# A change to a kernel

A Trainium2 kernel in raw Bass. Each change is traced through the code before it is run; then its result is given, and at the end why.

## The inputs

From the reference program:

~~~python
D_MODEL = 1024
BATCH = 1
SEQ = 128
DEPTH = 2
DEC_BATCH = 1
DEC_SEQ = 512
PAST_LEN = 128
GRID_W = 64
EPS = 1e-6
MIX_WIDTH = D_MODEL
POOL_WIDTH = D_MODEL // 4
POOL_GROUPS = 4
POOL_GROUP_DIM = POOL_WIDTH // POOL_GROUPS
POOL_WINDOWS = (2, 4, 8, 16)
GLA_HEADS = 4
GLA_DV = 64
GLA_DK = 32
GLA_WIDTH = GLA_HEADS * GLA_DV
GLA_GATE_RANK = 16
GLA_GATE_TAU = 16.0
GLA_CHUNK = 64
ATTN_HEADS = 8
ATTN_KV_HEADS = 2
ATTN_GROUP = ATTN_HEADS // ATTN_KV_HEADS
HEAD_DIM = 64
ATTN_WIDTH = ATTN_HEADS * HEAD_DIM
WINDOW = 128
ATTN_BLOCK = 128
ROPE_THETA = 10000.0
NEG_INF = -1e30
PEER_HEADS = 8
PEER_N_KEYS = 128
PEER_N_EXPERTS = PEER_N_KEYS * PEER_N_KEYS
PEER_QUERY_DIM = 128
PEER_TOPK = 16
PEER_TOKEN_BLOCK = 128
IN_SIZES = (POOL_WIDTH, GLA_HEADS * GLA_DK, GLA_HEADS * GLA_DK, GLA_WIDTH, GLA_WIDTH, GLA_GATE_RANK, GLA_GATE_RANK, ATTN_HEADS * HEAD_DIM, ATTN_KV_HEADS * HEAD_DIM, ATTN_KV_HEADS * HEAD_DIM)
IN_WIDTH = 1824
~~~

## The kernel

This version passes the check below. Parts that the changes do not touch are left out, as marked.

~~~python
import numpy as np
import concourse.bass as bass
from concourse import mybir
F32 = mybir.dt.float32
BF16 = mybir.dt.bfloat16
U32 = mybir.dt.uint32
ALU = mybir.AluOpType
ACT = mybir.ActivationFunctionType
AX = mybir.AxisListType.X
P = 128
D = 1024
DEPTH = 2
KT = D // P
NB = 5
# ... lines 15 to 28 left out
DB = (2, 3, 4)
ORDER = DB + GB
NG = len(GB) * P
ND = len(DB) * P
# ... lines 33 to 40 left out
NCAND = sum(n * m for _, n, m in PAIRS)
# ... lines 42 to 46 left out
def build(nc, a, out, depth=DEPTH):
# ... lines 48 to 57 left out
    proj = sb("proj", 10176)
    modbc = sb("modbc", 8 * D)
    arena = sb("arena", 16 * D)
# ... lines 61 to 76 left out
    ps = nc.alloc_psum_tensor("ps", [P, 8, 512], F32)
# ... lines 78 to 80 left out
    x_d = nc.dram_tensor("x_d", (len(DB), P, D), F32, kind="Internal").ap()
    gmat_d = nc.dram_tensor("gmat_d", (ND // CHUNK, P, NKEY, CHUNK), F32, kind="Internal").ap()
    def region(base, off, *dims):
        n = int(np.prod(dims))
        v = base[:, off:off + n]
        names = [f"d{i}" for i in range(len(dims))]
        if len(dims) > 1:
            v = v.rearrange("p (" + " ".join(names) + ") -> p " + " ".join(names), **dict(zip(names[1:], dims[1:])))
        return v
# ... lines 90 to 95 left out
    mb = modbc[:, :].rearrange("p (v m d) -> p v m d", v=2, m=4)
# ... lines 97 to 99 left out
    poolT = region(proj, 0, 2, PADW)
    gqT = region(proj, 1344, T)
    gkT = region(proj, 1984, T)
    gzT = region(proj, 2624, T)
    aqT = region(proj, 3264, 4, T)
    akT = region(proj, 5824, 7, P)
    gv = region(proj, 6720, NB, 256)
    gg = region(proj, 8000, NB, 256)
    av = region(proj, 9280, 7, P)
# ... lines 109 to 112 left out
    mixT = hT
# ... lines 114 to 140 left out
    g_mm, g_out, g_sent = sem("g_mm"), sem("g_out"), [sem("g_sent0"), sem("g_sent1")]
    ut_mm, ut_gelu, ut_gated, vt_mm = sem("ut_mm"), sem("ut_gelu"), sem("ut_gated"), sem("vt_mm")
    routed, row_used = sem("routed"), sem("row_used")
    wo_mm, x_ready, sums_ready, xn_ready = sem("wo_mm"), sem("x_ready"), sem("sums_ready"), sem("xn_ready")
    tr_done, hT_ready, q_mm, q_out = sem("tr_done"), sem("hT_ready"), sem("q_mm"), sem("q_out")
# ... lines 146 to 163 left out
    with nc.Block() as block:
        @block.sync
        def _(sp):
# ... lines 167 to 174 left out
        def _(dve):
# ... lines 176 to 187 left out
    silu = region(modbc, 0, 2, D)
    ada_junk = region(modbc, 2 * D, D)
    ada = region(modbc, 3 * D, ADA_RING, D)
# ... lines 191 to 207 left out
    with nc.Block() as block:
        @block.sync
        def _(sp):
            sp.dma_start(proj[:, 0:2 * D], bass.AP(tensor=a["c_rows"].tensor, offset=0, ap=[[0, P], [1, 2 * D]])).then_inc(loaded, 16)
# ... lines 212 to 216 left out
            sp.dma_start(silu_d, modbc[0:1, 0:2 * D]).then_inc(stored, 16)
            sp.wait_ge(stored, 16)
        @block.scalar
        def _(act):
            for at, wt, n in ((0, w_a, A_W), (A_W, w_b, B_W)):
                act.dma_start(wt, a["w_in"][0, :, at:at + n].rearrange("(k p) n -> p k n", p=P)).then_inc(win_landed, 16)
            act.wait_ge(loaded, 16)
            act.activation(modbc[:, 0:2 * D], proj[:, 0:2 * D], ACT.Exp, scale=-1.0).then_inc(ev["a_done"], 1)
            act.wait_ge(win_landed, 32)
        @block.vector
        def _(dve):
            c = Chain(dve, dve_step)
            dve.wait_ge(ev["a_done"], 1)
            rows2 = modbc[:, 0:2 * D]
            c.link(dve.tensor_scalar(rows2, rows2, 1.0, None, ALU.add))
            c.link(dve.reciprocal(rows2, rows2))
            dve.tensor_tensor(rows2, rows2, proj[:, 0:2 * D], ALU.mult).then_inc(ev["b_done"], 1)
# ... lines 234 to 241 left out
    for l in range(depth):
# ... lines 243 to 259 left out
        EARLY_UNITS = UNITS.index("kc") + 1
# ... lines 261 to 263 left out
        ACT_AT = {n: sum(BY_ACT[m] for m in UNITS[:i + 1]) for i, n in enumerate(UNITS)}
        DVE_AT = {n: sum(BY_DVE[m] for m in UNITS[:i + 1]) for i, n in enumerate(UNITS)}
# ... lines 266 to 296 left out
        cF, eB = region(modbc, 0, NB, P), region(modbc, T, NB, P)
        laF, laB = region(modbc, 2 * T, T), region(modbc, 3 * T, T)
        l1w = region(modbc, 4 * T, 2, T)
        tB, totF = region(modbc, 6 * T, 8), region(modbc, 6 * T + 8, 8)
        gnorm, bdm = region(modbc, 6 * T + 16, 256), region(modbc, 6 * T + 272, 256)
        ssg, msg, yg, zg = (region(modbc, 6 * T + 528 + i * 20, 20) for i in range(4))
        oS, oQ = region(modbc, 2 * T, NB, 256), region(modbc, 0, NB, 256)
        sg = region(modbc, 4 * T, NB, 256)
        prob = [region(modbc, 4448 + i * 512, 4, P) for i in range(3)] + [region(x, 672, 4, P)]
        probT = [region(modbc, 5984 + i * 512, 4, P) for i in range(4)]
        NP_ = len(prob)
        S = region(rows, 0, 10, 256)
# ... lines 309 to 334 left out
        with nc.Block() as block:
            @block.sync
            def _(sp):
                if l > 0:
                    sp.dma_start(xs_d.rearrange("b p d -> p b d"), xb).then_inc(x_spilled, 16)
                    for at, wt, n in ((0, w_a, A_W), (A_W, w_b, B_W)):
                        sp.dma_start(wt, a["w_in"][l, :, at:at + n].rearrange("(k p) n -> p k n", p=P)).then_inc(win_landed, 16)
# ... lines 342 to 378 left out
                sp.dma_start(xb[:, DB[0]:NB], x_src[DB[0]:NB].rearrange("b p d -> p b d")).then_inc(x_landed, 16)
# ... lines 380 to 384 left out
            def _(pool):
                pool.memset(proj[:, 0:2 * PADW], 0.0).then_inc(pads_ready, 1)
# ... lines 387 to 423 left out
            def _(pe):
# ... lines 425 to 484 left out
                def scores(p):
                    j, b = pairs_[p]
                    if p == 0:
                        pe.wait_ge(u_act, ACT_AT["av"])
                        pe.wait_ge(u_dve, DVE_AT["sw3"])
                    for g in range(2):
                        i = 2 * p + g
                        r = slice(64 * g, 64 * g + 64)
                        q = aqT[r, j, b * P:(b + 1) * P]
                        if i >= 2:
                            pe.wait_ge(p_ready, i - 1)
                        for n, (kt, mk) in enumerate(keys[b]):
                            dst = ps[:, g, n * P:(n + 1) * P]
                            k = ckT[r] if kt == CACHE else akT[r, kt]
                            mm = pe.matmul(dst, q, k, start=True, stop=mk is None)
                            if mk is not None:
                                mm = pe.matmul(dst, identb[:, :], amask[:, mk * P:(mk + 1) * P], start=False, stop=True)
                        mm.then_inc(s_done, 1)
# ... lines 503 to 512 left out
                def values(p):
                    j, b = pairs_[p]
                    if p >= 2:
                        pe.wait_ge(yt_sb, p - 1)
                    for g in range(2):
                        i = 2 * p + g
                        pe.wait_ge(pt_sb, i + 1)
                        for n, (kt, mk) in enumerate(keys[b]):
                            vv = cvr if kt == CACHE else av[:, kt]
                            mm = pe.matmul(ps[:, 4 + p % 2, g * HD:(g + 1) * HD], probT[i % 4][:, n], vv[:, g * HD:(g + 1) * HD],
                                           start=(n == 0), stop=(n == len(keys[b]) - 1))
                    mm.then_inc(av_done, 1)
# ... lines 525 to 579 left out
                def filler(n):
                    if n == "gz":
                        columns(n, w_b, 0, 32)
                    elif n == "gq":
                        columns(n, w_b, 32, P)
                    elif n == "gk":
                        columns(n, w_b, 32 + P, P)
                    elif n in ("p0", "p1"):
                        columns(n, w_b, 32 + 2 * P + int(n[1]) * P, P)
                    elif n[:2] == "gv":
                        gla_values(n)
                    elif n[:3] == "log":
                        decay_logits(n)
                    elif n[:4] == "conv":
                        pool_map(n)
                    elif n == "mod":
                        turn_mod()
                    else:
                        turn_gla(n)
# ... lines 599 to 626 left out
                for s in range(PSTEPS):
                    if s < NPAIR:
                        scores(s)
                    if s in SLOT1:
                        filler(SLOT1[s])
# ... lines 632 to 639 left out
                    if 2 <= s <= NPAIR + 1:
                        values(s - 2)
                    if s >= 3:
                        turn_y(s - 3)
                    if s in SLOT2:
                        filler(SLOT2[s])
# ... lines 646 to 653 left out
            def _(act):
# ... lines 655 to 657 left out
                def evac(n):
# ... lines 659 to 664 left out
                    elif n[:2] == "gv":
# ... lines 666 to 668 left out
                    elif n[:4] == "conv":
                        t = int(n[4])
                        act.activation(mixT[:, t, P:T], ps[:, 6, :], ACT.Identity, scale=pscale[:, t:t + 1]).then_inc(u_act, 1)
                    elif n[:2] == "gt":
                        act.activation(mixT[:, 2 + int(n[2]), P:T], ps[:, 6, :], ACT.Copy).then_inc(u_act, 1)
# ... lines 674 to 676 left out
                def exps(p):
                    j, b = pairs_[p]
                    w = len(keys[b]) * P
                    act.wait_ge(n_ready, 2 * p + 2)
                    for g in range(2):
                        i = 2 * p + g
                        if i >= NP_:
                            act.wait_ge(pt_done, i - NP_ + 1)
                        act.activation(prob[i % NP_][:, 0:len(keys[b])].rearrange("p n q -> p (n q)"), ps[:, g, 0:w], ACT.Exp,
                                       bias=ngm[:, i:i + 1], scale=HD ** -0.5, accum_out=den[:, i:i + 1]).then_inc(p_ready, 1)
                    act.activation(es[:, 2 * p:2 * p + 2], es[:, 2 * p:2 * p + 2], ACT.Exp).then_inc(es_ready, 1)
                def copy_y(p):
# ... lines 689 to 692 left out
                    else:
                        act.wait_ge(u_mm, AT["gv4"] + 1)
                        dst = mixT[:, 4 + j, b * P:(b + 1) * P]
                    act.activation(dst, ps[:, 4 + p % 2, P:2 * P], ACT.Copy).then_inc(yt_sb, 1)
                def gla_part(s):
# ... lines 698 to 720 left out
                    if s == 10:
                        act.wait_ge(yt_sb, NB)
                        act.activation(mixT[:, 4, :], ytmp, ACT.Copy).then_inc(y_moved, 1)
# ... lines 724 to 738 left out
                for s in range(PSTEPS):
                    if s < NPAIR:
                        exps(s)
# ... lines 742 to 747 left out
            def _(dve):
# ... lines 749 to 756 left out
                def evac(n):
# ... lines 758 to 771 left out
                    elif n == "av":
                        dve.tensor_copy(av[:, 5], ps[:, banks(n)[1], 0:P]).then_inc(u_dve, 1)
                    elif n == "kc":
                        dve.tensor_copy(kcb, ps[:, bk, 0:P]).then_inc(u_dve, 1)
                    elif n[:3] == "log":
# ... lines 777 to 779 left out
                    elif n[:4] == "conv":
                        t = int(n[4])
                        dve.tensor_scalar(mixT[:, t, 0:P], ps[:, 7, 0:P], pscale[:, t:t + 1], None, ALU.mult).then_inc(u_dve, 1)
                    elif n == "mod":
                        dve.tensor_copy(modt[0:2 * NMOD], ps[0:2 * NMOD, 6, 0:P]).then_inc(u_dve, 1)
                    elif n[:2] == "gt":
                        dve.tensor_copy(mixT[:, 2 + int(n[2]), 0:P], ps[:, 7, 0:P]).then_inc(u_dve, 1)
# ... lines 787 to 823 left out
                def refs(dst, cc, w, at):
                    n = T // w
                    v = lambda q: q.rearrange("p b (g w) -> p (b g) w", w=w)
                    return dve.tensor_tensor(v(dst), v(cc), v(cc)[:, :, at:at + 1].to_broadcast([P, n, w]), ALU.subtract)
# ... lines 828 to 954 left out
                    if s == KT0_STEP:
                        keys_out(0)
                    if KT0_STEP < s <= KT0_STEP + 2:
                        state_out(2 * (s - KT0_STEP) - 1)
                    if SC0_STEP <= s < SC0_STEP + NB:
                        chunk_probs(s - SC0_STEP)
                    gla_part(s)
                    if 1 <= s <= NPAIR:
                        copy_probs(s - 1)
                    if 2 <= s <= NPAIR + 1:
                        norm(s - 2)
        barrier()
# ... lines 967 to 975 stand in the diff
        sc2 = region(proj, 5120, R2, NKEY)
        hot = region(proj, 5120, HOTH, TOPK, NCAND)
        cand2 = region(proj, 5120, PH, NCAND)
        cand = region(proj, 7168, PH, NCAND)
        cidx = region(proj, 7568, PH, NCAND)
        ijU = region(proj, 7168, 2, SLOTS).bitcast(U32)
        ijF = region(proj, 7424, 2, SLOTS)
        topv = region(proj, 7968, PH, TOPK)
        posF = region(proj, 8096, PH, TOPK)
        eF = region(proj, 8224, PH, TOPK)
        zs = region(proj, 8352, PH)
        rz = region(proj, 8360, PH)
        siF = region(proj, 8368, R2, TOPK)
        siU = region(proj, 8624, R2, TOPK).bitcast(U32)
        posU = region(proj, 8624, PH, TOPK).bitcast(U32)
# ... lines 991 to 997 stand in the diff
        bring = region(x, (DB[0] + 1) * D, B_TOK, NKEY)
        staged = region(arena, 0, 2, NKEY, CHUNK)
        gring = region(arena, 0, GR, ND // CHUNK, JGRP, CHUNK)
        vtab = region(arena, GR * JGRP * ND, VR, D)
        utab = region(arena, 8192, UR, KT, P)
        wT = [region(arena, 11264 + q * ND, ND) for q in range(13)] + [region(rows, NG * KT + q * ND, ND) for q in range(8)]
# ... lines 1004 to 1010 stand in the diff
            late_junk = region(proj, 6 * D, D)
            late_ada = [region(proj, q * D, D) for q in (7, 8)]
            late_silu = [modbc[:, q:q + D] for q in (3 * D, 7 * D)]
        else:
            ring += [region(proj, q * D, D) for q in range(5, 9)] + [modbc[:, q:q + D] for q in (3 * D, 7 * D)]
        A_FROM = 6
        RING = len(ring)
        ysum = [hT[:, :, q * P:(q + 1) * P] for q in range(2)]
        tab_u, tab_v = a["peer_u"], a["peer_v"]
        Y_BANKS = (0, 1, 4, 5, 6, 7)
        ROUNDS = [("u", 0), ("u", 1), ("v", 0), ("v", 1)]
# ... lines 1022 to 1029 stand in the diff
        def slot(at):
            return at % EARLY if at < FIRST else (EARLY + at - FIRST) % RING
        slots = [slot(at) for at in range(NROWS)]
        before = [max([p for p in range(at) if slots[p] == slots[at]], default=None) for at in range(NROWS)]
        def landings(at):
            return 16 * (landed_before[slots[at]] + slots[:at].count(slots[at]) + 1)
        def rows_upto(j):
            return min(NROWS, (9 * (j + 1) + 1) // 2 if j < JBLK - U_AHEAD else 450 + (9 * (j - JBLK + U_AHEAD + 1) + 3) // 4)
        GELU_AT = [min(j for j in range(JBLK) if rows_upto(j) >= SLOTS * (b + 1)) for b in range(len(GB))]
        def act_marks(n):
            return n % 2 == 0
        def sc_row(r):
            return scH[r // PH][:, r % PH]
        with nc.Block() as block:
            @block.sync
            def _(sp):
# ... lines 1046 to 1064 left out
                def mod_rows(dst_m, src_m, n):
                    src = bass.AP(tensor=modrow_d.tensor, offset=l * 12 * D + src_m * D, ap=[[0, P], [6 * D, 2], [1, n * D]])
                    dst = modbc[:, :].rearrange("p (v n) -> p v n", v=2)[:, :, dst_m * D:(dst_m + n) * D]
# ... lines 1068 to 1076 left out
                sp.dma_start(xb[:, 0:DB[0]], (a["x"] if l == 0 else xs_d)[0:DB[0]].rearrange("b p d -> p b d")).then_inc(x_landed, 16)
                sp.dma_start(skT, a["skT"][l]).then_inc(sk_landed, 16)
                for i, b in enumerate(DB):
                    sp.wait_ge(x_ready, i + 1)
                    sp.dma_start(x_d[i], xb[:, b]).then_inc(x_kept, 16)
                sp.wait_ge(x_ready, NB)
                mod_rows(G1, 5, 1).then_inc(g2_landed, 16)
                sp.wait_ge(q_mm, NQ)
                for j in range(U_HEAD + UR):
# ... lines 1086 to 1091 left out
                for j in range(U_HEAD + UR, U_AHEAD + UR):
                    load_u(j)
                    if j - U_HEAD - UR + 1 < VR:
                        load_g(j - U_HEAD - UR + 1)
                        load_v(j - U_HEAD - UR + 1)
                for j in range(JBLK):
                    load_u(U_AHEAD + UR + j)
# ... lines 1099 to 1110 left out
                    if U_AHEAD + j == JBLK:
                        sp.wait_ge(x_kept, 16 * len(DB))
# ... lines 1113 to 1115 left out
            def _(pool):
                for n in range(ND // 4):
                    if act_marks(n):
                        continue
                    d, q = n // (P // 4), n % (P // 4)
                    if n < A_GRP:
                        pool.wait_ge(x_kept, 16 * len(DB))
                    pool.wait_ge(tr_out, d + 1)
                    if n >= A_GRP:
                        pool.wait_ge(g_mm, n - A_GRP + 1)
                    for t in range(4):
                        pool.tensor_scalar(agrp[n % A_GRP][:, t], iota128[:, :], ijgT[:, d % 2, 0, 4 * q + t:4 * q + t + 1], 0.0,
                                           ALU.add, ALU.is_equal).then_inc(p_made, 1)
                pool.wait_ge(sc_mm, NB)
                pool.wait_ge(routed, 1)
                for at in range(NROWS):
# ... lines 1132 to 1138 stand in the diff
                    if before[at] is not None:
                        pool.wait_ge(row_used, before[at] + 1)
                    pool.indirect_dma_start(ring[slots[at]], None, tab, bass.IndirectOffsetOnAxis(
                        ap=eidx[:, b * SLOTS + q:b * SLOTS + q + 1], axis=0)).then_inc(row_landed[slots[at]], 16)
            @block.vector
            def _(dve):
                c = Chain(dve, dve_step)
                def residual(i):
                    b = WO[i]
                    v = min(b, 1)
                    if i == 0:
                        dve.wait_ge(loaded, 16)
# ... lines 1151 to 1157 stand in the diff
                    b = WO[i]
                    dve.wait_ge(sums_ready, i + 1)
                    dve.tensor_scalar(col(ms, b), col(ss, b), 1.0 / D, EPS, ALU.mult, ALU.add).then_inc(ms_made, 1)
                def normed(i):
                    b = WO[i]
                    v = min(b, 1)
                    m, y, z = col(ms, b), col(yy, b), col(zz, b)
                    dve.wait_ge(ms_made, i + 1)
                    dve.wait_ge(root_made, i + 1)
                    c.link(dve.tensor_tensor(z, y, y, ALU.mult))
                    c.link(dve.tensor_tensor(z, z, m, ALU.mult))
                    c.link(dve.tensor_scalar(z, z, -0.5, 1.5, ALU.mult, ALU.add))
                    c.link(dve.tensor_tensor(y, y, z, ALU.mult))
                    if b in DB:
                        dve.tensor_scalar(rb[:, b], xb[:, b], y, None, ALU.mult).then_inc(xn_ready, 1)
                        return
                    c.link(dve.scalar_tensor_tensor(out=rb[:, b], in0=xb[:, b], scalar=y, in1=mb[:, v, A2],
                                                    op0=ALU.mult, op1=ALU.mult))
                    dve.tensor_tensor(rb[:, b], rb[:, b], mb[:, v, SH2], ALU.add).then_inc(xn_ready, 1)
                def pairs():
                    c.link(dve.tensor_copy(siF, siU))
                    c.link(dve.tensor_scalar(siF[:, PH:R2], siF[:, PH:R2], float(NKEY), None, ALU.mult))
                    for lst, dst in ((sv, cand), (siF, cidx)):
                        at = 0
                        for i0, ni, nj in PAIRS:
                            c.done(dve.tensor_tensor(
                                dst[:, :, at:at + ni * nj].rearrange("p h (i j) -> p h i j", j=nj),
                                lst[:, 0:PH, i0:i0 + ni].unsqueeze(3).to_broadcast([P, PH, ni, nj]),
                                lst[:, PH:R2, 0:nj].unsqueeze(2).to_broadcast([P, PH, ni, nj]), ALU.add))
                            at += ni * nj
# ... lines 1188 to 1201 left out
                def gated(k, b):
                    if b in DB:
# ... lines 1204 to 1213 left out
                    if b in DB:
# ... lines 1215 to 1220 left out
                def route(k, step):
# ... lines 1222 to 1227 left out
                    elif step == 1:
                        strike(range(0, PH))
                    elif step == 2:
                        strike(range(PH, R2))
                        dve.sem_inc(sc_read, 1)
                    elif step == 3:
# ... lines 1234 to 1236 left out
                    elif step == 4:
# ... lines 1238 to 1240 left out
                        if 1 <= k <= len(DB):
                            dve.wait_ge(tr_mm, k)
                        pairs()
                    elif step == 5:
# ... lines 1245 to 1251 left out
                    elif step == 6:
# ... lines 1253 to 1259 left out
                    elif step == 7:
                        experts(0)
                        experts(HOTH)
                    elif step == 8:
# ... lines 1264 to 1268 left out
                def scatter_rows(d, step):
                    if step == 0:
                        dve.wait_ge(tr_out, d + 1)
                        dve.wait_ge(x_kept, 16 * len(DB))
                    for t in range(16 * step, 16 * step + 16):
                        n = d * P + t
                        if n >= B_TOK and t % 4 == 0:
                            dve.wait_ge(g_mm, (n - B_TOK) // 4 + 1)
                        dve.tensor_scalar(bring[:, n % B_TOK], iota128[:, :], ijgT[:, d % 2, 1, t:t + 1],
                                          ijgT[:, d % 2, 2, t:t + 1], ALU.is_equal, ALU.mult).then_inc(b_made, 1)
                residual(0)
                mean(0)
                normed(0)
                residual(1)
                mean(1)
# ... lines 1284 to 1310 stand in the diff
                    kind, b = ROUNDS[at // SLOTS]
                    row = ring[slots[at]]
                    dve.wait_ge(row_landed[slots[at]], landings(at))
                    if kind == "u":
                        dve.tensor_tensor_reduce(out=row, in0=row, in1=rb[:, b], scale=1.0, scalar=0.0, op0=ALU.mult, op1=ALU.add,
                                                 accum_out=dots[:, b, q:q + 1]).then_inc(row_used, 1)
                        return
                    row = row.rearrange("p (k t) -> p k t", k=KT)
                    if q == 0:
                        dve.wait_ge(gelu_ready, b + 1)
                        c.link(dve.tensor_tensor(coef[:, b], dots[:, b], gates[:, b * SLOTS:(b + 1) * SLOTS], ALU.mult))
                    if q < 2:
                        dve.tensor_scalar(ysum[q], row, coef[:, b, q:q + 1], None, ALU.mult).then_inc(row_used, 1)
                    else:
                        dve.wait_ge(row_used, at - 1)
                        dve.scalar_tensor_tensor(out=ysum[q % 2], in0=row, scalar=coef[:, b, q:q + 1],
                                                 in1=ysum[q % 2], op0=ALU.mult, op1=ALU.add).then_inc(row_used, 1)
                def row_end(at):
                    q = at % SLOTS
                    kind, b = ROUNDS[at // SLOTS]
                    if q < SLOTS - 1:
                        return
                    dve.wait_ge(row_used, at + 1)
# ... lines 1334 to 1345 left out
                for j in range(JBLK):
# ... lines 1347 to 1349 left out
                    w = wT[j % CR].rearrange("p (c t) -> p c t", t=CHUNK)
# ... lines 1351 to 1355 left out
                    for at in range(done, rows_upto(j)):
                        row_op(at)
                        row_end(at)
# ... lines 1359 to 1369 left out
                dve.wait_ge(vt_mm, JBLK)
                dve.wait_ge(x_back, 16)
                for d, b in enumerate(DB):
                    y = rb[:, b]
                    yv = ps[:, Y_BANKS[2 * d]:Y_BANKS[2 * d] + 2, :].rearrange("p a n -> p (a n)")
                    c.link(dve.tensor_tensor(y, yv, mb[:, 1, G1], ALU.mult))
                    c.link(dve.tensor_tensor(xb[:, b], x_again[:, d], y, ALU.add))
                c.link(dve.tensor_scalar(lofs[:, :], lofs[:, :], float(N_EXP), None, ALU.add))
            @block.scalar
            def _(act):
                c = Chain(act, act_step)
                def square(i):
# ... lines 1382 to 1387 stand in the diff
                def turned_rows(i):
                    b = WO[i]
                    bank = TR_BANKS[i]
                    act.wait_ge(tr_done, i + 1)
                    if b in DB:
                        for k in range(KT):
                            act.activation(hT[:, k, b * P:(b + 1) * P], ps[:, bank + k // 4, (k % 4) * P:(k % 4 + 1) * P], ACT.Identity,
                                           scale=mT[:, 1, 4, k:k + 1], bias=mT[:, 1, 3, k:k + 1]).then_inc(hT_ready, 1)
                        return
                    for half in range(2):
                        act.activation(hT[:, 4 * half:4 * half + 4, b * P:(b + 1) * P],
                                       ps[:, bank + half, :].rearrange("p (k t) -> p k t", k=4), ACT.Copy).then_inc(hT_ready, 1)
                def query_out(u):
                    b0, nb, h0, nh, bank = QUNITS[u]
                    act.wait_ge(q_mm, u + 1)
                    act.activation(qTb[:, b0:b0 + nb, h0:h0 + nh].rearrange("p b h t -> p h b t"),
                                   ps[:, bank, :].rearrange("p (h b t) -> p h b t", h=nh, b=nb), ACT.Copy).then_inc(q_out, 1)
                def scores_out(k):
                    if k >= NB:
                        return
                    act.wait_ge(sc_mm, k + 1)
                    if k >= 1:
                        act.wait_ge(sc_read, k)
                    for half in range(2):
                        ins = act.activation(scH[half].rearrange("p r k -> p (r k)"),
                                             ps[:, 4 + 2 * half:6 + 2 * half, :].rearrange("p a n -> p (a n)"), ACT.Copy)
                        ins.then_inc(sc_half, 1)
                    act.wait_ge(sc_half, 2 * k + 2)
                    act.sem_inc(sc_ready, 1)
                def exps(k):
                    act.wait_ge(ex_in, k + 1)
                    act.activation(topv, topv, ACT.Exp).then_inc(ex_out, 1)
                def gelu(j):
                    act.wait_ge(ut_mm, j + 1)
                    if j >= CR:
                        act.wait_ge(vt_mm, j - CR + 1)
                    act.activation(wT[j % CR], ps[:, 2 + j % 2, 0:ND], ACT.Gelu).then_inc(ut_gelu, 1)
# ... lines 1425 to 1431 stand in the diff
                    c.link(act.activation(ijgT[:, d % 2, 0], ps[:, 0, 0:P], ACT.Copy, scale=-1.0))
                    act.activation(ijgT[:, d % 2, 1:3].rearrange("p a t -> p (a t)"), ps[:, 0, P:3 * P], ACT.Copy).then_inc(tr_out, 1)
                def mark_rows(n):
                    if not act_marks(n):
                        return
                    if n < A_GRP:
                        act.wait_ge(x_kept, 16 * len(DB))
                    if n >= A_GRP:
                        act.wait_ge(g_mm, n - A_GRP + 1)
                    d, q = n // (P // 4), n % (P // 4)
                    four = agrp[n % A_GRP]
                    for t in range(4):
                        c.done(act.activation(four[:, t], iota128[:, :], ACT.Abs, bias=ijgT[:, d % 2, 0, 4 * q + t:4 * q + t + 1]))
                    c.wait()
                    act.activation(four, four, ACT.Relu, scale=-1.0, bias=1.0).then_inc(a_made, 1)
                def spread(d, step):
                    for q in range(4 * step, 4 * step + 4):
                        n = d * (P // 4) + q
                        ch = n // (CHUNK // 4)
                        act.wait_ge(g_mm, n + 1)
                        if ch >= 2 and n % (CHUNK // 4) == 0:
                            act.wait_ge(g_sent[ch % 2], 16 * (ch // 2))
                        t0 = 4 * (n % (CHUNK // 4))
                        act.activation(staged[:, ch % 2, :, t0:t0 + 4],
                                       ps[:, n % 2, :].rearrange("p (t j) -> p j t", t=4), ACT.Copy).then_inc(g_out, 1)
                        if n % (CHUNK // 4) == CHUNK // 4 - 1:
                            act.wait_ge(g_out, n + 1)
# ... lines 1459 to 1483 stand in the diff
                    turned_out(k - 1)
                    for q in range(A_GRP):
# ... lines 1486 to 1496 stand in the diff
                while j < U_AHEAD:
                    gelu(j)
                    j += 1
                for j in range(JBLK):
                    if U_AHEAD + j < JBLK:
                        gelu(U_AHEAD + j)
                    if j == 8 - S_EARLY:
                        exps(LAST_K)
                    if j in GELU_AT:
                        b = GELU_AT.index(j)
                        act.wait_ge(dots_ready, b + 1)
# ... lines 1508 to 1533 stand in the diff
                    mm.then_inc(tr_done, 1)
                def query(u):
# ... lines 1536 to 1544 stand in the diff
                    for h in range(nh):
                        for k in range(KT):
                            mm = pe.matmul(ps[:, bank, h * n:(h + 1) * n], w_q[:, k, (h0 + h) * P:(h0 + h + 1) * P],
                                           hT[:, k, b0 * P:b0 * P + n], start=(k == 0), stop=(k == KT - 1))
                    mm.then_inc(q_mm, 1)
                def scores(k):
# ... lines 1551 to 1557 stand in the diff
                        pe.wait_ge(sc_ready, k)
                    for half in range(2):
                        r = slice(64 * half, 64 * half + 64)
                        for h in range(PH):
                            mm = pe.matmul(ps[:, 4 + 2 * half + h // 4, (h % 4) * P:(h % 4 + 1) * P],
                                           qTb[r, b, h], skT[r, h], start=True, stop=True)
                    mm.then_inc(sc_mm, 1)
                def u_stage(j):
                    if j >= JBLK:
                        return
                    pe.wait_ge(ut_landed[j % UR], 16 * (j // UR + 1))
                    if j < 2:
                        pe.wait_ge(q_out, NQ)
                    else:
                        pe.wait_ge(ut_gelu, j - 1)
                    for k in range(KT):
                        mm = pe.matmul(ps[:, 2 + j % 2, 0:ND], utab[:, j % UR, k], hT[:, k, NG:T], start=(k == 0), stop=(k == KT - 1))
                    mm.then_inc(ut_mm, 1)
                def turn(d):
                    b = DB[d]
                    pe.wait_ge(ij_ready, d + 1)
# ... lines 1579 to 1585 stand in the diff
                    pe.wait_ge(tr_out, d + 1)
                def place(d, step):
                    for q in range(4 * step, 4 * step + 4):
                        n = d * (P // 4) + q
                        if act_marks(n):
                            pe.wait_ge(a_made, n // 2 + 1)
                        else:
                            pe.wait_ge(p_made, 4 * (n // 2) + 4)
                        pe.wait_ge(b_made, 4 * n + 4)
                        if n >= 2:
                            pe.wait_ge(g_out, n - 1)
                        for t in range(4):
                            mm = pe.matmul(ps[:, n % 2, t * P:(t + 1) * P], agrp[n % A_GRP][:, t], bring[:, (4 * n + t) % B_TOK],
                                           start=True, stop=True)
                        mm.then_inc(g_mm, 1)
                def v_stage(j):
                    pe.wait_ge(vt_landed[j % VR], 16 * (j // VR + 1))
                    pe.wait_ge(ut_gated, j + 1)
                    for d in range(len(DB)):
                        for c2 in range(2):
# ... lines 1606 to 1628 stand in the diff
                j = 0
                for k in range(1, HEAD_K + 1):
# ... lines 1631 to 1641 stand in the diff
                    u_stage(j)
                    j += 1
                pe.wait_ge(sc_ready, NB)
                pe.wait_ge(g_out, ND // 4)
                for j in range(JBLK):
                    u_stage(U_AHEAD + j)
                    v_stage(j)
        for r in range(RING):
            landed_before[r] += slots.count(r)
        barrier()
    fg = region(proj, 0, D)
    f_sums, ms_ready, y_ready, o_ready = ev["a_done"], ev["b_done"], ev["c_done"], ev["d_done"]
    with nc.Block() as block:
        @block.sync
        def _(sp):
# ... lines 1657 to 1662 left out
        def _(act):
# ... lines 1664 to 1668 left out
        def _(dve):
# ... lines 1670 to 1769 left out
~~~

## The check

Each version is built for the chip and then run in the instruction-level simulator with its race detector on. The run must end, and the outputs must be finite and agree with the reference within bounds. A version can fail by a data race, a semaphore race, a deadlock, NaN or inf, wrong values, a read of memory that it has not written, or a refusal by the build. The simulator fills memory that was never written with NaN and refuses most reads of bytes that still belong to an earlier tile. The race detector takes semaphore waits and drains, with what follows from them, as order. Queue order serves between TensorE's matmuls and transposes, except in the row-tile case below; on another engine it does not order a compute instruction's write after an earlier compute instruction's read, whatever the distance. It also counts as data races, when nothing orders them, two engines on one PSUM bank and 32-partition quadrant, reads included; two matmuls from different row tiles of one tiling mode into one bank and quadrant; and two Pool instructions in which different Q7 cores both read or both write the same 16 partitions, the cores being counted from each operand's start partition. A wait on an engine's compute instruction covers its earlier compute instructions. Most reads of SBUF or PSUM bytes last written under another tensor's name are refused, padding included.

## Change 1, to the kernel above

~~~diff
--- before.py
+++ after.py
@@ -967,9 +967,9 @@
         R2 = 2 * PH
         HOTH = 2
         WO = (2, 3, 4, 0, 1)
-        QUNITS = ([(2, 2, 2 * i, 2, i) for i in range(4)] + [(4, 1, 4 * i, 4, 2 + i) for i in range(2)]
-                  + [(0, 2, 2 * i, 2, 2 + i % 2) for i in range(4)])
-        TR_BANKS = (4, 6, 2, 2, 2)
+        QUNITS = [(b, 1, 4 * i, 4, 2 + i) for b in DB for i in range(2)] + [(0, 2, 2 * i, 2, 2 + i % 2) for i in range(4)]
+        OP_BANKS = (0, 2, 0, 0, 2)
+        TR_BANKS = (4, 2, 2, 2, 2)
         HT_COUNT = (KT, 2 * KT, 3 * KT, 3 * KT + 2, 3 * KT + 4)
         NQ = len(QUNITS)
         qTb = region(proj, 0, NB, PH, P)
@@ -991,7 +991,7 @@
         sv = region(proj, 8880, R2, TOPK)
         skT = region(proj, 9136, PH, NKEY)
         scH = (region(modbc, 3 * D, PH, NKEY), region(modbc, 7 * D, PH, NKEY))
-        ijgT = region(modbc, 6 * D, 2, 3, P)
+        ijgT = region(modbc, 2 * D, 2, 3, P)
         dots = region(modbc, 6 * D, len(GB), SLOTS)
         coef = region(modbc, 6 * D + NG, len(GB), SLOTS)
         agrp = [region(x, DB[0] * D + q * 4 * NKEY, 4, NKEY) for q in range(2)] + [region(modbc, D + q * 4 * NKEY, 4, NKEY) for q in range(2)]
@@ -1004,7 +1004,7 @@
         wT += [region(x, DB[0] * D + q * ND, ND) for q in range(8)]
         CR = len(wT)
         x_again = region(arena, 8192, len(DB), D)
-        ring = [region(proj, q * D, D) for q in range(5)] + [modbc[:, q:q + D] for q in (2 * D, 5 * D, D)]
+        ring = [region(proj, q * D, D) for q in range(5)] + [modbc[:, q:q + D] for q in (5 * D, 2 * D, D)]
         EARLY = len(ring)
         if l + 1 < depth:
             ring += [region(proj, 5 * D, D)]
@@ -1022,8 +1022,8 @@
         NROWS = len(ROUNDS) * SLOTS
         FIRST = 3 * EARLY
         STEPS, G_STEPS = 10, 8
-        G_U = {1: (6, 7), 2: range(G_STEPS), 3: range(G_STEPS)}
-        U_HEAD, U_AHEAD = 18, CR - 1
+        G_U = {1: (), 2: (4, 5, 6, 6, 7, 7), 3: (0, 1, 2, 2, 3, 4, 4, 5, 6, 7, 7)}
+        U_HEAD, U_AHEAD = sum(len(v) for v in G_U.values()), CR - 1
         S_EARLY = 6
         HEAD_K = len(DB)
         LAST_K = NB - 1
@@ -1132,7 +1132,7 @@
                     kind, b = ROUNDS[at // SLOTS]
                     q = at % SLOTS
                     tab = tab_u if kind == "u" else tab_v
-                    if at == EARLY - 1:
+                    if at == EARLY - 2:
                         pool.wait_ge(g_mm, ND // 4)
                     if at == FIRST:
                         pool.wait_ge(routed, 2)
@@ -1151,7 +1151,7 @@
                     if b in GB:
                         dve.wait_ge(x_landed, 16)
                     dve.wait_ge(wo_mm, i + 1)
-                    bank = 2 * (i % 2)
+                    bank = OP_BANKS[i]
                     c.link(dve.tensor_tensor(rb[:, b], ps[:, bank:bank + 2, :].rearrange("p a n -> p (a n)"), mb[:, v, G1], ALU.mult))
                     dve.tensor_tensor(xb[:, b], xb[:, b], rb[:, b], ALU.add).then_inc(x_ready, 1)
                 def mean(i):
@@ -1284,27 +1284,28 @@
                 normed(1)
                 for step in range(STEPS):
                     route(0, step)
+                    if step == 1:
+                        residual(2)
                     if step == 2:
-                        residual(2)
+                        mean(2)
                     if step == 3:
-                        mean(2)
-                    if step == 4:
                         normed(2)
+                    if step == 7:
                         residual(3)
-                    if step == 5:
+                    if step == 8:
                         mean(3)
-                    if step == 6:
-                        normed(3)
-                    if step == 7:
-                        residual(4)
-                    if step == 8:
-                        mean(4)
-                normed(4)
+                normed(3)
                 for k in range(1, HEAD_K + 1):
                     for step in range(STEPS):
                         route(k, step)
                         if step < G_STEPS:
                             scatter_rows(k - 1, step)
+                        if k == 1 and step == 3:
+                            residual(4)
+                        if k == 1 and step == 4:
+                            mean(4)
+                        if k == 1 and step == 5:
+                            normed(4)
                 dve.sem_inc(routed, 1)
                 def row_op(at):
                     q = at % SLOTS
@@ -1382,6 +1383,8 @@
                     b = WO[i]
                     act.wait_ge(x_ready, i + 1)
                     act.activation(rb[:, b], xb[:, b], ACT.Square, accum_out=col(ss, b)).then_inc(sums_ready, 1)
+                def root(i):
+                    b = WO[i]
                     act.wait_ge(ms_made, i + 1)
                     c.link(act.activation(col(zz, b), col(ms, b), ACT.Ln))
                     act.activation(col(yy, b), col(zz, b), ACT.Exp, scale=-0.5).then_inc(root_made, 1)
@@ -1425,7 +1428,7 @@
                 def turned_out(d):
                     act.wait_ge(tr_mm, d + 1)
                     if d == 0:
-                        act.wait_ge(xn_ready, NB)
+                        act.wait_ge(xn_ready, 4)
                     if d >= 2:
                         act.wait_ge(b_made, (d - 1) * P)
                         act.wait_ge(p_made, (d - 1) * (P // 2))
@@ -1459,25 +1462,38 @@
                             act.dma_start(gmat_d[ch], staged[:, ch % 2]).then_inc(g_sent[ch % 2], 16)
                         if q + A_GRP < P // 4:
                             mark_rows(n + A_GRP)
-                def filler_out(step):
-                    if step < 2:
-                        turned_rows(3 + step)
-                    else:
-                        query_out(4 + step)
+                def filler_out(k, step):
+                    if (k, step) == (1, 0):
+                        turned_rows(3)
+                    elif (k, step) == (1, 4):
+                        square(4)
+                    elif (k, step) == (1, 5):
+                        root(4)
+                    elif (k, step) == (1, 6):
+                        turned_rows(4)
+                    elif (k, step) == (1, 7):
+                        query_out(6)
+                    elif k == 2 and step < 3:
+                        query_out(7 + step)
                 square(0)
+                root(0)
                 turned_rows(0)
                 square(1)
+                root(1)
+                query_out(0)
+                query_out(1)
+                scores_out(0)
                 turned_rows(1)
-                for u in range(4):
-                    query_out(u)
-                scores_out(0)
+                square(2)
+                root(2)
+                query_out(2)
+                query_out(3)
                 scores_out(1)
-                square(2)
+                turned_rows(2)
                 square(3)
-                turned_rows(2)
+                exps(0)
+                root(3)
                 query_out(4)
-                square(4)
-                exps(0)
                 query_out(5)
                 j = 0
                 for k in range(1, HEAD_K + 1):
@@ -1486,11 +1502,10 @@
                         mark_rows((k - 1) * (P // 4) + q)
                     for step in range(G_STEPS):
                         spread(k - 1, step)
-                        if k == 1 and step < 6:
-                            filler_out(step)
+                        filler_out(k, step)
                         if step == 3:
                             scores_out(k + 1)
-                        if step in G_U[k]:
+                        for _ in range(G_U[k].count(step)):
                             gelu(j)
                             j += 1
                     exps(k)
@@ -1508,26 +1523,25 @@
                         act.activation(dots[:, b], dots[:, b], ACT.Gelu).then_inc(gelu_ready, 1)
             @block.tensor
             def _(pe):
-                def out_proj(i):
+                def out_proj(i, halves=(0, 1)):
                     b = WO[i]
                     if i in (2, 3):
-                        pe.wait_ge(q_out, 2 * (i - 1))
+                        pe.wait_ge(x_ready, 2 * i - 3)
                     if i == 4:
-                        pe.wait_ge(x_ready, 3)
-                    for n in range(2):
+                        pe.wait_ge(hT_ready, HT_COUNT[3])
+                    for n in halves:
                         for k in range(KT):
-                            mm = pe.matmul(ps[:, 2 * (i % 2) + n, :], mixT[:, k, b * P:(b + 1) * P],
+                            mm = pe.matmul(ps[:, OP_BANKS[i] + n, :], mixT[:, k, b * P:(b + 1) * P],
                                            w_out[:, k, n * 512:(n + 1) * 512], start=(k == 0), stop=(k == KT - 1))
-                    mm.then_inc(wo_mm, 1)
+                    if 1 in halves:
+                        mm.then_inc(wo_mm, 1)
                 def turn_rows(i):
                     b = WO[i]
                     pe.wait_ge(xn_ready, i + 1)
-                    if i == 2:
-                        pe.wait_ge(x_ready, 4)
-                    if i == 3:
-                        pe.wait_ge(q_out, 6)
+                    if 1 <= i <= 3:
+                        pe.wait_ge(q_out, 2 * i)
                     if i == 4:
-                        pe.wait_ge(hT_ready, HT_COUNT[3])
+                        pe.wait_ge(x_ready, NB)
                     for k in range(KT):
                         mm = pe.transpose(ps[:, TR_BANKS[i] + k // 4, (k % 4) * P:(k % 4 + 1) * P],
                                           rb[:, b, k * P:(k + 1) * P], ident[:, :])
@@ -1536,9 +1550,9 @@
                     b0, nb, h0, nh, bank = QUNITS[u]
                     if u == 0:
                         pe.wait_ge(wq_landed, 16)
-                    pe.wait_ge(hT_ready, HT_COUNT[1 if u < 4 else 2 if u < 6 else 4])
-                    if u < 4:
-                        pe.wait_ge(x_ready, 1 + u // 2)
+                    pe.wait_ge(hT_ready, HT_COUNT[u // 2 if u < 6 else 4])
+                    if u < 2:
+                        pe.wait_ge(x_ready, 2)
                     if u >= 8:
                         pe.wait_ge(q_out, u - 1)
                     n = nb * P
@@ -1551,7 +1565,7 @@
                     if k >= NB:
                         return
                     b = ORDER[k]
-                    pe.wait_ge(q_out, (4, 4, 6, NQ, NQ)[k])
+                    pe.wait_ge(q_out, (2, 4, 6, NQ, NQ)[k])
                     if k == 0:
                         pe.wait_ge(sk_landed, 16)
                     else:
@@ -1579,7 +1593,7 @@
                     if d >= 1:
                         pe.wait_ge(g_out, d * (P // 4))
                     else:
-                        pe.wait_ge(x_ready, NB)
+                        pe.wait_ge(x_ready, 4)
                     pe.transpose(ps[:, 0, 0:P], ijF[:, 0], ident[:, :])
                     pe.transpose(ps[:, 0, P:2 * P], ijF[:, 1], ident[:, :])
                     pe.transpose(ps[:, 0, 2 * P:3 * P], gates[:, b * SLOTS:(b + 1) * SLOTS], ident[:, :]).then_inc(tr_mm, 1)
@@ -1606,23 +1620,32 @@
                             mm = pe.matmul(ps[:, Y_BANKS[2 * d + c2], :], wT[j % CR][:, d * P:(d + 1) * P],
                                            vtab[:, j % VR, c2 * 512:(c2 + 1) * 512], start=(j == 0), stop=(j == JBLK - 1))
                     mm.then_inc(vt_mm, 1)
-                def filler(step):
-                    if step < 2:
-                        turn_rows(3 + step)
-                    else:
-                        query(4 + step)
+                def filler(k, step):
+                    if (k, step) == (1, 0):
+                        turn_rows(3)
+                    elif (k, step) in ((1, 1), (1, 2)):
+                        out_proj(4, (step - 1,))
+                    elif (k, step) == (1, 6):
+                        turn_rows(4)
+                    elif (k, step) == (1, 7):
+                        query(6)
+                    elif k == 2 and step < 3:
+                        query(7 + step)
                 out_proj(0)
                 out_proj(1)
                 turn_rows(0)
+                out_proj(2, (0,))
+                query(0)
+                query(1)
+                scores(0)
                 turn_rows(1)
-                for u in range(4):
-                    query(u)
-                scores(0)
-                out_proj(2)
-                out_proj(3)
+                out_proj(2, (1,))
+                query(2)
+                query(3)
                 scores(1)
-                out_proj(4)
+                out_proj(3, (0,))
                 turn_rows(2)
+                out_proj(3, (1,))
                 query(4)
                 query(5)
                 scores(2)
@@ -1631,11 +1654,10 @@
                     turn(k - 1)
                     for step in range(G_STEPS):
                         place(k - 1, step)
-                        if k == 1 and step < 6:
-                            filler(step)
-                        if step == 6:
-                            scores(k + 2)
-                        if step in G_U[k]:
+                        filler(k, step)
+                        if (k, step) in ((2, 3), (2, 6)):
+                            scores(k + 1 + (step == 6))
+                        for _ in range(G_U[k].count(step)):
                             u_stage(j)
                             j += 1
                 while j < U_AHEAD:
~~~

### Trace

1. Hunks in order.
 - QUNITS becomes one block and four heads per unit for blocks 2, 3, 4 (banks 2, 3), then the same four for blocks 0 and 1. NQ stays 10. OP_BANKS is (0,2,0,0,2), TR_BANKS (4,2,2,2,2).
 - `ijgT` moves from modbc 6D to 2D.
 - Ring slots 5 and 6 swap to 5D, 2D.
 - G_U gives 0 + 6 + 11 = 17 head stages, and U_HEAD = 17.
 - Pool's `g_mm` wait moves to row 6.
 - DVE: residual's bank; residual/mean/normed(2), (3) shift inside route(0), and (4) goes into k=1 steps 3, 4, 5.
 - ACT: `square` splits off `root`; `turned_out(0)` waits `xn_ready` 4; new `filler_out`, new opening order.
 - PE: `out_proj` in halves, new waits, `out_proj(4)` at k=1 steps 1 and 2, queries 6 to 9 from (1,7) to (2,2), scores(3) and (4) at k=2 steps 3 and 6.

2. PE banks in the opening. out_proj(0) takes 0,1; out_proj(1) takes 2,3; turn_rows(0) takes 4,5. `out_proj(2,(0,))` waits `x_ready` 1, so residual(0) has read bank 0. query(0) waits `x_ready` 2 and `hT_ready` 8. scores(0) writes 4 to 7 after `q_out` 2, and bank 4,5's reader was covered by `hT_ready` 8. turn_rows(1) on 2,3 waits `q_out` 2. query(2) waits `hT_ready` 16. out_proj(3) waits `x_ready` 3, residual(2) having read 0,1. turn_rows(2) waits `q_out` 4; query(4) waits 24. Closed.

3. PE banks in the loop. turn(0) writes bank 0 after `x_ready` 4 (residual(3)). turn_rows(3) waits `q_out` 6; out_proj(4) waits `hT_ready` 26 for banks 2,3; turn_rows(4) waits `x_ready` 5; query(6) waits 28; query(8), (9) wait `q_out` 7, 8; u_stage(0) waits `q_out` 10. No PSUM conflict.

4. Deadlock? ACT's scores_out(1) needs `sc_read` 1 from route(0,2). DVE first does residual(2) at step 1, needing `wo_mm` 3 from `out_proj(2,(1,))`, which stands behind turn_rows(1) only. ACT root(2) needs mean(2), after route(0,2). square(3) needs residual(3) at step 7; it precedes exps(0), and root(3) precedes normed(3) only. In k=1, residual(4) needs `wo_mm` 5, so place(0,2) with `b_made` 48: scatter steps 0 to 2 gave it. mean(4) needs square(4) behind spread(0,4), which needs `g_mm` 20 and `b_made` 80, given by scatter step 4 before mean(4). normed(4) likewise needs `b_made` 96. scores(3) at (2,3) needs `sc_ready` 3 from ACT's (1,3). No cycle in the printed lines.

5. `ijgT` at 2D is row v=0, m=2 of `mb`. Block 0 uses v=0 (normed(3)), block 1 uses v=1. `turned_out(0)` waits `xn_ready` 4, so normed(3)'s v=0 reads are over. Ring slot 6 at 2D waits `g_mm` 96, and place waits `a_made`, `p_made`, `b_made`, so every `ijgT` read is over. Slot 5 at 5D was read by normed(4); Pool waits `sc_mm` 5, PE having waited `xn_ready` 5 first. Closed.

6. Does anything overwrite `w_out` before `out_proj(4)` now reads it? Before, out_proj(4) was issued ahead of scores(2) and of the whole k loop. Now it stands after place(0,1) and place(0,2). In the loop ACT writes `staged = region(arena, 0, 2, NKEY, CHUNK)` from spread(0,0) on. The line defining `w_out` is left out, so its place must be derived.

7. Sizes. `w_out[:, k, n*512:...]` is 8 x 1024 words, `w_q` also 8 x 1024; both come to a PE that multiplies them with the fp32 regions. Arena has 16D = 16384 words. proj 10176, modbc 8192, arena 16384, and x, rows, hT at 5120 each make 50112 words, 200448 bytes. The usable space is about 208 KiB, the Trainium skill's SBUF page says; about 12,400 bytes are left, too little for 32768 bytes of fp32 `w_out`. proj from 5120 has 5056 words, and below it is `qTb`, written by query_out(0) before out_proj(2). rows receive residuals, modbc the modulation. So `w_out` lies in the arena, with `w_q`.

8. Which half? The passing code ran query(6) to query(9), readers of `w_q`, at k=1 steps 2 to 5, after spread(0,0) had written staged. So `w_q` avoids staged. `utab` at 8192 is loaded only after `pe` reached `q_mm` NQ (`sp.wait_ge(q_mm, NQ)`), and wT starts at 11264: `w_q` is words 8192 to 16383. Two fp32 weights fill the arena exactly, which leaves `w_out` at 0 to 8191, where staged lies. The one reservation is the unseen dtype and line.

9. By hand. spread(0,0) handles n = 0..3, ch = 0: `staged[:, 0, :, t0:t0+4]` with t0 = 0, 4, 8, 12 writes arena words j*CHUNK + t for all 128 j. These are words of the low k rows of `w_out`. On ACT this precedes filler_out(1,0) = turned_rows(3), whose `hT_ready` 26 is what out_proj(4) waits for. So out_proj(4) always reads after the first overwriting: block 1's projection would be wrong.

10. Is it also unordered? PE: place(0,1) issues n = 4..7; n = 7 waits `g_out` 6. Then `out_proj(4,(0,))` waits only `hT_ready` 26. ACT's spread(0,1) writes staged for n = 6 and 7 after `g_mm` 7 and 8, and nothing makes out_proj(4) wait for `g_out` 7 or 8, nor ACT for out_proj(4). The ACT write and the PE read of the same arena words are unordered. The second half at step 2 repeats it against n = 10, 11. The removed order was PE's own: out_proj(4) in the queue before any place, with `g_mm` gating spread.

11. Remaining places. wT for j = 13..16 lies in rows of blocks 2 to 4, whose transposes are done. wT in the `w_q` words starts at (2,4), after query(9) at (2,2) through `q_out` 10. bring over xb blocks 3, 4 waits `x_kept` 48 and `tr_out` 1, covering square and normed. U_HEAD 17 matches both PE and ACT counts. These close.

12. Weighing: waits, banks, the `ijgT` move and ring swap hold. The moved `out_proj(4)` reads `w_out` under live `staged` writes. The stale contents would give wrong values at the end, but the detector would meet the unordered ACT write and PE read of arena first. The forecast is a data race, with the layout inferred by space and by the queries' old position.

Verdict before the run: it fails with a data race (chance of passing: 13 in 100).

### Result

The version failed with a data race.

~~~text
RaceCondition: Single-core race (core 0)
READ(arena) without proper synchronization with prior op WRITE(arena) which is Activation instruction #232, but this READ is only synchronized with Activation instructions through #231.
Prior Instruction I-9516 : ACT Activation wait:S[g_mm]>=7 out=[dt.float32@arena_set+24:[[16384, 128], [32, 128], [1, 4]]] in=[dt.float32@ps_set:[[4096, 128], [1, 128], [128, 4]], 0, 1, 0] func=ActivationFunctionType.Copy  update:S[g_out]++1
Current Instruction I-10867 :  PE Matmult wait:S[hT_ready]>=26 out=[dt.float32@ps_set+1024:[[4096, 128], [1, 512]]] in=[dt.float32@arena_set:[[16384, 128], [1, 512]], dt.float32@colsT_set+128:[[5120, 128], [1, 128]]] start_tensor_calc=True stop_tensor_calc=False tile_size=(128, 128) tile_position=(0, 0) 
~~~

## Trying a fix

Steps 9 and 10 found this: Activation's I-9516, waiting `g_mm` 7, writes `staged` at arena+24, and PE's I-10867, waiting only `hT_ready` 26, reads arena for `out_proj(4)`. The repair must issue that projection before the first `place`, while `w_out` is intact.

~~~diff
--- before.py
+++ after.py
@@ -1301,5 +1301,5 @@
                         if step < G_STEPS:
                             scatter_rows(k - 1, step)
-                        if k == 1 and step == 3:
+                        if k == 1 and step == 0:
                             residual(4)
                         if k == 1 and step == 4:
@@ -1529,5 +1529,5 @@
                         pe.wait_ge(x_ready, 2 * i - 3)
                     if i == 4:
-                        pe.wait_ge(hT_ready, HT_COUNT[3])
+                        pe.wait_ge(q_out, 6)
                     for n in halves:
                         for k in range(KT):
@@ -1539,8 +1539,10 @@
                     b = WO[i]
                     pe.wait_ge(xn_ready, i + 1)
-                    if 1 <= i <= 3:
+                    if 1 <= i <= 2:
                         pe.wait_ge(q_out, 2 * i)
+                    if i == 3:
+                        pe.wait_ge(x_ready, NB)
                     if i == 4:
-                        pe.wait_ge(x_ready, NB)
+                        pe.wait_ge(hT_ready, HT_COUNT[3])
                     for k in range(KT):
                         mm = pe.transpose(ps[:, TR_BANKS[i] + k // 4, (k % 4) * P:(k % 4 + 1) * P],
@@ -1624,6 +1626,4 @@
                     if (k, step) == (1, 0):
                         turn_rows(3)
-                    elif (k, step) in ((1, 1), (1, 2)):
-                        out_proj(4, (step - 1,))
                     elif (k, step) == (1, 6):
                         turn_rows(4)
@@ -1649,4 +1649,5 @@
                 query(4)
                 query(5)
+                out_proj(4)
                 scores(2)
                 j = 0
~~~

Every `staged` write waits on `g_mm`, which now follows `out_proj(4)` in PE order. Banks 2 and 3 pass from queries 4 and 5 to the projection by `q_out` 6, to `turn_rows(3)` by `x_ready` 5, and to `turn_rows(4)` by `hT_ready` 26. `residual(4)` after scatter step 0 comes early enough for `turn_rows(3)`, so no waiting cycle appears. The main risk is a second fault of the large change, hidden in unprinted lines. Chance of passing: 77 in 100.

The patched version passed the check.

The pass confirms that the patch cures the fault, by order and not by quieting the check; the patched version was not run on a chip. It gives up the split of `out_proj(4)` between place steps and `residual(4)` at step 3. No hunk was tested alone. "must issue that projection before the first `place`" is too strong: standing ahead of the first `g_mm` increment suffices, as would a `staged` region apart from `w_out`.

## Why change 1 failed

The deciding rule is the checker's: an ACT write and a PE read of the same bytes need a wait that covers the earlier of the two. Before the change `out_proj(4)` stood ahead of every `place` in PE's queue, and each spread waits `g_mm`, so its wait covered the projection's reads.

A chip would be harmed too: the writes for n = 0 to 3 precede the projection on every schedule, so block 1 would be multiplied by overwritten weights (not run).

The trace in hindsight. Steps 9 and 10 decided it, and both hold. The result settles the doubt of steps 6 to 8: fp32 weights are read from arena word 0, so the place inferred for `w_out` from left-out lines was right.

Step 7 is false in "written by query_out(0) before out_proj(2)": `out_proj(2, (0,))` is issued before `query(0)`, and only `out_proj(2, (1,))` and the later projections follow it. Its conclusion stands. Step 1 is loose in placing normed(3) inside route(0): the diff puts it after the loop over the route(0) steps. Nothing later rests on that. Step 4 is wrong that `out_proj(2,(1,))` stands behind turn_rows(1) "only": `query(0)`, `query(1)` and `scores(0)` stand ahead of it too. No printed wait of theirs needs residual(2), so that part of the deadlock argument stands.

Step 4 rests on left-out `route` steps for exps(0), and step 5 on unseen mb indices for what normed(4) reads. The patched version passed, with `out_proj(4)` and `residual(4)` moved and the waits on banks 2 and 3 changed, so no second fault showed.

To carry over. When a matmul is moved later past a loop whose output staging reuses an arena, find where its weights lie and check that no staging write to those bytes can run before that matmul has read them; a wait meant for the PSUM bank does not by itself protect the weights.
